# A change to a kernel

A Trainium2 kernel in Tile. Each change is traced through the code before it is run; then its result is given, and at the end why.

## The inputs

From the reference program:

~~~python
D_MODEL = 1024
BATCH = 1
SEQ = 512
DEPTH = 1
D_RNN = D_MODEL // 2
N_RNN_BLOCKS = 8
RNN_BLOCK = D_RNN // N_RNN_BLOCKS
CONV_WIDTH = 4
CONV_LEFT = 2
LRU_C = 8.0
N_ATTN_HEADS = 8
HEAD_DIM = 64
D_ATTN = N_ATTN_HEADS * HEAD_DIM
DILATED_PATTERNS = ((128, 1), (512, 4), (2048, 16))
Q_BLOCK = 128
N_BUCKETS = 32
MAX_DISTANCE = 1024
D_MIX = D_RNN + D_ATTN
D_IN = 2 * D_RNN + 3 * D_ATTN
D_FF = 4 * D_MODEL
EPS = 1e-6
NEG_INF = -1e30
kernel_name = "hybrid_rglru_dilated_attn_block"
_drawn_inputs = setup_inputs
def setup_inputs(seed: int = 0) -> dict:
    key = jax.random.key(seed)
    ks = jax.random.split(key, 24)
    f32 = jnp.float32
    def nrm(k, shape, s):
        return jax.random.normal(k, shape, f32) * s
    def gain(k, shape):
        return 1.0 + 0.02 * jax.random.normal(k, shape, f32)
    def lam(k):
        u = jax.random.uniform(k, (DEPTH, D_RNN), f32, minval=0.9, maxval=0.999)
        s = u ** (1.0 / LRU_C)
        return jnp.log(s) - jnp.log1p(-s)
    return {
        "x": jax.random.normal(ks[0], (BATCH, SEQ, D_MODEL), f32),
        "attn_norm_g": gain(ks[1], (DEPTH, D_MODEL)),
        "w_in": nrm(ks[2], (DEPTH, D_MODEL, D_IN), D_MODEL ** -0.5),
        "conv_w": nrm(ks[3], (DEPTH, CONV_WIDTH, D_RNN), CONV_WIDTH ** -0.5),
        "conv_b": nrm(ks[4], (DEPTH, D_RNN), 0.01),
        "lru_wa_fwd": nrm(ks[5], (DEPTH, N_RNN_BLOCKS, RNN_BLOCK, RNN_BLOCK), RNN_BLOCK ** -0.5),
        "lru_ba_fwd": nrm(ks[6], (DEPTH, D_RNN), 0.01),
        "lru_wx_fwd": nrm(ks[7], (DEPTH, N_RNN_BLOCKS, RNN_BLOCK, RNN_BLOCK), RNN_BLOCK ** -0.5),
        "lru_bx_fwd": nrm(ks[8], (DEPTH, D_RNN), 0.01),
        "lru_lam_fwd": lam(ks[9]),
        "lru_wa_bwd": nrm(ks[10], (DEPTH, N_RNN_BLOCKS, RNN_BLOCK, RNN_BLOCK), RNN_BLOCK ** -0.5),
        "lru_ba_bwd": nrm(ks[11], (DEPTH, D_RNN), 0.01),
        "lru_wx_bwd": nrm(ks[12], (DEPTH, N_RNN_BLOCKS, RNN_BLOCK, RNN_BLOCK), RNN_BLOCK ** -0.5),
        "lru_bx_bwd": nrm(ks[13], (DEPTH, D_RNN), 0.01),
        "lru_lam_bwd": lam(ks[14]),
        "rel_bias": nrm(ks[15], (N_BUCKETS, N_ATTN_HEADS), 0.5),
        "norm_rnn_g": gain(ks[16], (DEPTH, D_RNN)),
        "norm_attn_g": gain(ks[17], (DEPTH, D_ATTN)),
        "w_out": nrm(ks[18], (DEPTH, D_MIX, D_MODEL), D_MIX ** -0.5),
        "mlp_norm_g": gain(ks[19], (DEPTH, D_MODEL)),
        "w_up": nrm(ks[20], (DEPTH, D_MODEL, D_FF), D_MODEL ** -0.5),
        "w_down": nrm(ks[21], (DEPTH, D_FF, D_MODEL), D_FF ** -0.5),
        "final_norm_g": gain(ks[22], (D_MODEL,)),
    }
def setup_inputs(seed=0):
    import zlib
    import numpy as np
    out = dict(_drawn_inputs(seed))
    spreads = {}
    factors = {'lru_ba_fwd': 41.056,
     'lru_bx_fwd': 31.713,
     'lru_ba_bwd': 41.651,
     'lru_bx_bwd': 30.773,
     'norm_rnn_g': 74.933,
     'norm_attn_g': 79.315,
     'mlp_norm_g': 14.172,
     'final_norm_g': 22.615}
    for name, (base, spread) in spreads.items():
        noise = np.random.default_rng([zlib.crc32(name.encode()), seed]).standard_normal(out[name].shape)
        drawn = base * np.exp(spread * noise) if base else spread * noise
        out[name] = __import__('jax').numpy.asarray(drawn.astype(out[name].dtype))
    for name, factor in factors.items():
        out[name] = (out[name] * factor).astype(out[name].dtype)
    return out
~~~

## The kernel

This version passes the check below. Parts that the changes do not touch are left out, as marked.

~~~python
import math
from collections import deque
from contextlib import ExitStack
import numpy as np
import concourse.bass as bass
import concourse.tile as tile
from concourse import mybir
from concourse._compat import with_exitstack
from concourse.masks import make_identity
FT = mybir.dt.float32
FR = mybir.dt.float32r
AF = mybir.ActivationFunctionType
OP = mybir.AluOpType
P = 128
S = 512
D = 1024
KD = D // P
NH = 8
DH = 64
NBUCK = 32
MAXD = 1024
PATTERNS = ((128, 1), (512, 4), (2048, 16))
EPS = 1e-6
LRU_C = 8.0
NEG = -1e30
DFF = 4096
NF = DFF // P
PRE = 6
SC = (22, 23, 25, 27, 29, 31, 33, 35, 43, 45, 47, 49, 51, 53, 55, 57)
HF = NF // 2
NQ = HF // 4
TH = S // 2
VEC = {}
# ... lines 34 to 39 left out
NVEC = _o
NB3 = 3 * NBUCK + 1
STEPS = (
    "n0 n1 n2 4:11 4:t1 n3 4:t2 4:21 4:22 4:t3 8:11 8:t1 4:t4 8:t2 8:21 8:22 8:t3 12:11 12:t1 8:t4 12:t2 12:22 12:t3 12:21 12:t4",
    "0:11 0:t1 0:21 0:t2 0:22 0:t3 8:11 8:t1 0:t4 8:t2 8:21 8:22 8:t3 12:11 12:t1 8:t4 12:t2 12:21 12:22 12:t3 4:11 4:t1 12:t4 4:t2 4:22 4:t3 4:21 4:t4")
QUADS = ((4, 8, 12), (0, 8, 12, 4))
ON_ACT = {(h, f, k) for h in range(2) for f in QUADS[h] if (h, f) != (0, 4) for k in ("21", "22", "t3", "t4")}
def up_steps(h):
    return [("n", int(s[1:])) if s[0] == "n" else (s.split(":")[1], int(s.split(":")[0])) for s in STEPS[h].split()]
def up_quadrants(w, f):
    a = w[f:f + 4].reshape(2, 2, P, 2, S).transpose(3, 0, 2, 1, 4)
    w[f:f + 4] = a.reshape(4, P, 2 * S).copy()
# ... lines 52 to 55 left out
        half = window // (2 * dil)
# ... lines 57 to 72 left out
def bias_rows(a):
    b, last = a[:NBUCK], a[NBUCK:]
    return np.concatenate([b, b, last, np.zeros((NBUCK - 1, a.shape[1]), np.float32), last], axis=0)
@with_exitstack
def hybrid_kernel(ctx: ExitStack, tc, xw, xT, w_in, w_v, w_out, w_up, w_dn, gates, vecs, rel, onehot, fg, out):
    nc = tc.nc
    consts = ctx.enter_context(tc.tile_pool(name="consts", bufs=1))
    big = ctx.enter_context(tc.tile_pool(name="big", bufs=1))
    stream = ctx.enter_context(tc.tile_pool(name="stream", bufs=3))
    work = ctx.enter_context(tc.tile_pool(name="work", bufs=1))
    dram = ctx.enter_context(tc.tile_pool(name="dram", bufs=1, space=bass.MemoryType.DRAM))
    psum = ctx.enter_context(tc.tile_pool(name="psum", bufs=1, space=bass.MemoryType.PSUM))
    ctx.enter_context(tc.manual_schedule(engines={nc.tensor.engine, nc.scalar.engine, nc.vector.engine, nc.gpsimd.engine}))
    act = nc.scalar.activation
    stt = nc.vector.scalar_tensor_tensor
    NG = 48
    def g_(name, dt=FT, shape=(P, S)):
        return work.tile(list(shape), dt, name=name, tag="g", bufs=NG)
    def small(name, w):
        return work.tile([P, w], FT, name=name, tag="sm%d" % w, bufs=8)
    def ps_(name, tag):
        return psum.tile([P, S], FT, name=name, tag=tag, bufs={"pj": 4, "gs": 2, "et": 2}[tag])
    def f(t):
        return t.bitcast(FT)
    vt = consts.tile([P, NVEC], FT, name="vt")
    nc.scalar.dma_start(vt, vecs)
    def vec(n, i):
        return vt[:, VEC[n] + i:VEC[n] + i + 1]
    ones = consts.tile([P, P], FT, name="ones")
    nc.vector.memset(ones, 1.0)
    epsb = consts.tile([P, 1], FT, name="epsb")
    nc.vector.memset(epsb, EPS)
    ident = consts.tile([P, P], FT, name="ident")
    make_identity(nc, ident)
    mhalf = consts.tile([P, 4], FT, name="mhalf")
    nc.gpsimd.memset(mhalf, -0.5)
    warm = consts.tile([P, 1], FT, name="warm")
    act(warm, epsb, AF.Exp)
    pwarm = ps_("pwarm", "et")
    for _ in range(8):
        nc.tensor.matmul(pwarm[:, :P], lhsT=ones, rhs=ones, start=True, stop=True)
    def softplus_consts():
        ts, tt = nc.gpsimd.tensor_scalar, nc.gpsimd.tensor_tensor
        lam = vt[:, VEC["lam"]:VEC["lam"] + 8]
        e8, sp, z, z2, pl = [small(n, 8) for n in ("e8", "sp8", "z8", "z28", "pl8")]
        cneg = consts.tile([P, 8], FT, name="cneg")
        chalf = consts.tile([P, 8], FT, name="chalf")
        stt(e8, lam, -1.0, lam, op0=OP.mult, op1=OP.max)
        nc.vector.tensor_scalar(sp, lam, -1.0, 0.0, op0=OP.mult, op1=OP.max)
        yield
        act(e8, e8, AF.Exp, scale=-1.0)
        yield
        nc.vector.tensor_scalar(z, e8, 2.0, None, op0=OP.add)
        nc.vector.reciprocal(z, z)
        tt(z, z, e8, op=OP.mult)
        tt(z2, z, z, op=OP.mult)
        ts(pl, z2, 1.0 / 19, 1.0 / 17, op0=OP.mult, op1=OP.add)
        for c in (15, 13, 11, 9, 7, 5, 3, 1):
            if c == 7:
                yield
            tt(pl, pl, z2, op=OP.mult)
            ts(pl, pl, 1.0 / c, None, op0=OP.add)
        tt(pl, pl, z, op=OP.mult)
        ts(pl, pl, 2.0, None, op0=OP.mult)
        tt(sp, pl, sp, op=OP.add)
        ts(cneg, sp, -LRU_C, None, op0=OP.mult)
        ts(chalf, sp, 0.5 * LRU_C, None, op0=OP.mult)
        yield cneg, chalf
    spc = softplus_consts()
    next(spc)
    chunks = []
    chunks.extend([None] * 3)
    chunks.append(w_in[3])
    for kp in range(4):
        chunks.append(w_v[kp])
    for ct in range(4, 8):
        chunks.append(w_in[ct])
    for p in range(4):
        chunks.append(w_in[12 + p])
        chunks.append(w_in[8 + p])
    for h in range(2):
        for c in range(4):
            chunks.append(w_out[h, c])
    cu, cq, cd_ = {}, {}, []
    for h in range(2):
        for kind, f0 in up_steps(h):
            if kind == "n":
                cu[h, f0] = len(chunks)
                chunks.append(w_up[h * HF + f0])
            else:
                cq[h, f0, kind] = len(chunks)
                chunks.append((h, kind, f0, "u"))
        cd_.append(len(chunks))
        for a, b in (("11", "s1"), ("s2", "22"), ("s3", "21")):
            for q in range(NQ):
                chunks.extend([(h, a, q), (h, b, q)])
        chunks.extend([(h, "s4", q) for q in range(NQ)])
    C_V, C_G, C_QK, C_WO, C_UP = 4, 8, 12, 20, 28
    raws, splits = {}, {}
    st = {"rc": 0}
    def ublock(h, b, f):
        return w_up[h * HF + f + {"11": 0, "12": 1, "21": 2, "22": 3}[b]]
    def source(c):
        if not isinstance(c, tuple):
            return c
        return ublock(*c[:3]) if len(c) == 4 else wblock(*c)
    def wblock(h, b, q):
        return w_dn[h, int(b[1]) - 1, (int(b[0]) - 1) * NQ + q]
    plain = deque(i for i, c in enumerate(chunks) if c is not None and not (isinstance(c, tuple) and c[1][0] in "st"))
    def emit_dma():
        if plain:
            i = plain.popleft()
            r = stream.tile([P, 1024], FT, name="wraw", tag="wraw", bufs=3)
            nc.sync.dma_start(r, source(chunks[i]))
            raws[i] = r
    held, swap = {}, {}
    for (h, f0, kind), i in cq.items():
        if kind == "11" and (h, f0) != (0, 4):
            swap[i], swap[i + 1] = i + 1, i
    def conv_hi(i):
        if i < len(chunks):
            i = swap.get(i, i)
            hi = stream.tile([P, 1024], FR, name="whi", tag="whi", bufs=4)
            act(hi, raws[i], AF.Copy)
            splits[i] = (hi,)
    def conv_lo(i):
        if i < len(chunks):
            i = swap.get(i, i)
            r = raws.pop(i)
            lo = stream.tile([P, 1024], FR, name="wlo", tag="wlo", bufs=4)
            nc.vector.tensor_tensor(lo, r, f(splits[i][0]), op=OP.subtract)
            splits[i] += (lo,)
            c = chunks[i]
            if isinstance(c, tuple) and len(c) == 4:
                h, kind, f0 = c[:3]
                if kind == "t1" and cq[h, f0, "t2"] not in raws:
                    nc.gpsimd.dma_start(r, ublock(h, "22", f0), accum_op=OP.add)
                    raws[cq[h, f0, "t2"]] = r
                elif kind == "22":
                    t = raws[cq[h, f0, "t3"]]
                    nc.vector.tensor_tensor(t, t, r, op=OP.add)
                elif kind in ("t2", "21"):
                    held[kind] = r
                    if len(held) == 2:
                        t = held.pop("t2")
                        nc.vector.tensor_tensor(t, t, held.pop("21"), op=OP.add)
                        raws[cq[h, f0, "t4"]] = t
                        emit_dma()
                if kind in ("11", "22"):
                    emit_dma()
            elif isinstance(c, tuple) and c[1][0] == "s":
                nxt = {"s1": ("s2", "22"), "s2": ("s4", "21")}.get(c[1])
                if nxt:
                    nc.gpsimd.dma_start(r, wblock(c[0], nxt[1], c[2]), accum_op=OP.add)
                    raws[cd_[c[0]] + {"s2": 2 * NQ + 2 * c[2], "s4": 6 * NQ + c[2]}[nxt[0]]] = r
            else:
                emit_dma()
    def feed(c, k):
        if k == 2:
            conv_hi(c + 3)
        elif k == 4:
            conv_lo(c + 3)
    def feed_q(c, k):
        if k == 1:
            conv_hi(c + 3)
        elif k == 5:
            conv_lo(c + 3)
    def mm3(o, a, b, first, last, on=False):
        nc.tensor.matmul(o, lhsT=a[0], rhs=b[0], start=bool(first), stop=False, skip_group_check=on)
        nc.tensor.matmul(o, lhsT=a[0], rhs=b[1], start=False, stop=False, skip_group_check=on)
        nc.tensor.matmul(o, lhsT=a[1], rhs=b[0], start=False, stop=bool(last), skip_group_check=on)
    gwr = {}
    def gate_load(t):
        gwr[t] = g_("gwr", shape=(P, 4 * DH))
        nc.sync.dma_start(gwr[t], gates[t])
    h_hi = big.tile([P, KD, S], FR, name="h_hi", tag="bigA")
    h_lo = big.tile([P, KD, S], FR, name="h_lo", tag="bigB")
    XW = S + 3 * P
    xwt, w3 = [], []
    for k in range(KD):
        if 4 <= k < 7:
            xwt.append(stream.tile([P, 1024], FT, name="wraw", tag="wraw", bufs=3)[:, :XW])
        else:
            xwt.append(work.tile([P, 1024], FT, name="tw", tag="tw", bufs=4)[:, :XW])
        if k == 0:
            nc.sync.dma_start(xwt[0][:, :S], xw[0][:, :S])
            nc.sync.dma_start(xwt[0][:, S:], xw[0][:, S:])
        else:
            nc.sync.dma_start(xwt[k], xw[k])
    sqx = {}
    def cvx(k):
        x, w = xwt[k][:, :S], xwt[k][:, S:]
        act(h_hi[:, k, :], x, AF.Copy, scale=vec("ag", k))
        hi, lo = g_("w3h", FR), g_("w3l", FR)
        if k == 0:
            nc.vector.tensor_copy(hi[:, :3 * P], w)
        else:
            act(hi[:, :3 * P], w, AF.Copy)
        stt(h_lo[:, k, :], x, vec("ag", k), f(h_hi)[:, k, :], op0=OP.mult, op1=OP.subtract)
        nc.vector.tensor_tensor(lo[:, :3 * P], w, f(hi)[:, :3 * P], op=OP.subtract)
        w3.append((hi, lo))
    def sq(k):
        sqx[k] = g_("sqx")
        act(sqx[k], xwt[k][:, :S], AF.Square)
    def addsq(k):
        nc.vector.tensor_tensor(sqx[0], sqx[0], sqx.pop(k), op=OP.add)
    cvx(0)
    next(spc)
    sq(0)
    next(spc)
    for k in range(1, KD):
        cvx(k)
        sq(k)
        if k >= 2:
            addsq(k - 1)
    emit_dma()
    for t in range(4):
        gate_load(t)
    emit_dma()
    addsq(7)
    emit_dma()
    def hk(k):
        return (h_hi[:, k, :], h_lo[:, k, :])
    def wk(c, k):
        if c < 3:
            return tuple(t[:, c * P:(c + 1) * P] for t in w3[k])
        hi, lo = splits[c]
        return (hi[:, k * P:(k + 1) * P], lo[:, k * P:(k + 1) * P])
    def fan(t, c, n, w):
        base = t[:, c:c + 1]
        return bass.AP(tensor=base.tensor, offset=base.offset, ap=[base.ap[0]] + ([[1, n]] if n > 1 else []) + [[0, w]])
    def rows_of(cols, tag):
        pr = ps_("prow", tag)
        for tt in range(4):
            nc.tensor.transpose(pr[:, tt * P:(tt + 1) * P], cols(tt), ident)
        return pr
    def rstd_cols(ssc, n):
        v = small("rv", 4)
        nc.vector.tensor_scalar(v, ssc, 1.0 / n, EPS, op0=OP.mult, op1=OP.add)
        r = consts.tile([P, 4], FT, name="rcol_%d" % st["rc"])
        st["rc"] += 1
        nc.gpsimd.tensor_tensor(r, v, mhalf, op=OP.pow)
        return r
    def row_tile(cols, tag):
        pr = rows_of(lambda tt: fan(cols, tt, 1, P), tag)
        r = g_("rrow")
        act(r, pr, AF.Copy)
        return r
    def col_sums(ss, tag):
        pc = ps_("pcs", tag)
        for tt in range(4):
            nc.tensor.matmul(pc[:, tt:tt + 1], lhsT=ss[:, tt * P:(tt + 1) * P], rhs=ones[:, 0:1], start=True, stop=True)
        return pc[:, 0:4]
# ... lines 326 to 336 left out
    relt = consts.tile([NB3, P], FT, name="relt")
    oht = [work.tile([NB3, S], FT, name="oht", tag="g", bufs=NG) for _ in range(2)]
    nbd = dram.tile([NH, 2 * S], FT, name="nbd")
    ohr = []
    relr = consts.tile([NB3, P], FR, name="relr")
    def bias_round(i):
        if i == 0:
            r = slice(NBUCK, 2 * NBUCK)
            nc.vector.tensor_copy(relr, relt)
            nc.vector.tensor_tensor(relr[r], relt[r], f(relr)[r], op=OP.subtract)
        t = work.tile([NB3, S], FR, name="ohr", tag="g", bufs=NG)
        ohr.append(t)
        r = slice(3 * NBUCK, NB3)
        nc.vector.tensor_copy(t, oht[i])
        nc.vector.tensor_tensor(t[r], oht[i][r], f(t)[r], op=OP.subtract)
    def bias_prep():
        for i in range(2):
            pbz = ps_("pbias", "pj")
            nc.tensor.matmul(pbz, lhsT=relr, rhs=ohr[i], start=True, stop=True)
            nbs = g_("nbs", shape=(NH, S))
            nc.vector.tensor_scalar(nbs, pbz[0:NH, :], -1.0, None, op0=OP.mult)
            nc.scalar.dma_start(nbd[:, i * S:(i + 1) * S], nbs)
    tws = {}
    def load_tw(h):
        t = work.tile([P, 1024], FT, name="tw", tag="tw", bufs=4)[:, :896]
        ap = bass.AP(tensor=nbd.tensor, offset=nbd.offset + h * 2 * S, ap=[[1, P], [1, 896]])
        nc.sync.dma_start(t, ap)
        tws[h] = t
    halves = (slice(0, 64), slice(64, 128))
    xc, gt, gact = {}, {}, {}
    xrt = {}
    def conv_a(t, pp):
        xr = g_("xr")
        nc.vector.tensor_tensor(xr, pp, rstd, op=OP.mult)
        c = g_("xc")
        act(c, xr, AF.Identity, scale=vec("w2", t), bias=vec("cb", t))
        xrt[t], xc[t] = xr, c
    def conv_b(t):
        xr, c = xrt.pop(t), xc[t]
        stt(c[:, 2:], xr[:, :S - 2], vec("w0", t), c[:, 2:], op0=OP.mult, op1=OP.add)
        stt(c[:, 1:], xr[:, :S - 1], vec("w1", t), c[:, 1:], op0=OP.mult, op1=OP.add)
        stt(c[:, :S - 1], xr[:, 1:], vec("w3", t), c[:, :S - 1], op0=OP.mult, op1=OP.add)
        xcs[t] = swapped("xcs", c)
    xcs = {}
    def swapped(name, t):
        o = g_(name)
        for b in range(2):
            nc.sync.dma_start(o[halves[1 - b]], t[halves[b]])
        return o
    def lru_gates(t):
        pg = [ps_("pg", "pj") for _ in range(4)]
        for j in range(2):
            for d in range(2):
                for b in range(2):
                    c = slice((2 * d + j) * DH, (2 * d + j + 1) * DH)
                    nc.tensor.matmul(pg[2 * d + j][halves[b ^ d]], lhsT=gwr[t][halves[b], c], rhs=xc[t][halves[b]], start=True, stop=True)
        for m in (0, 2, 1, 3):
            gact[t, m] = g_("ga")
            act(gact[t, m], pg[m], AF.Sigmoid, bias=vec(("ba0", "bx0", "ba1", "bx1")[m], t))
    def lru_x(t):
        for m, x in ((1, xc[t]), (3, xcs.pop(t))):
            o = gact[t, m]
            nc.vector.tensor_tensor(o, o, x, op=OP.mult)
        del gwr[t], xc[t]
    lru_a, lru_t = {}, {}
    def lru_exp(t):
        for d in range(2):
            r = gact[t, 2 * d]
            a = g_("la")
            act(a, r, AF.Exp, scale=cneg[:, d * 4 + t:d * 4 + t + 1])
            act(r, r, AF.Tanh, scale=chalf[:, d * 4 + t:d * 4 + t + 1])
            lru_a[t, d] = a
    def lru_sqrt(t):
        for d in range(2):
            act(gact[t, 2 * d], gact[t, 2 * d], AF.Sqrt)
    def lru_gelu(t):
        act(gt[t], gt[t], AF.Gelu_apprx_tanh)
    def scan_ops(t):
        hs = []
        def one(d):
            def pre():
                r, ix, a = gact[t, 2 * d], gact.pop((t, 2 * d + 1)), lru_a[t, d]
                stt(r, a, 1.0, r, op0=OP.add, op1=OP.mult)
                nc.vector.tensor_tensor(ix, ix, r, op=OP.mult)
                hs.append(ix)
            def run():
                r, ix, a = gact.pop((t, 2 * d)), hs.pop(), lru_a.pop((t, d))
                if d == 0:
                    nc.vector.tensor_tensor_scan(r, a, ix, 0.0, op0=OP.mult, op1=OP.add)
                else:
                    nc.vector.tensor_tensor_scan(r[:, ::-1], a[:, ::-1], ix[:, ::-1], 0.0, op0=OP.mult, op1=OP.add)
                hs.append(r)
            return [pre, run]
        ops = one(0)
        p1, r1 = one(1)
        def pre1():
            keep = hs.pop()
            p1()
            hs.append(keep)
            hs[0], hs[1] = hs[1], hs[0]
        def keep_hs():
            r1()
            hs[1] = swapped("hs", hs[1])
            scanned[t] = hs
        return ops + [pre1, keep_hs]
    scanned = {}
    def scan_ops_end(t):
        def both():
            hs, g = scanned.pop(t), gt.pop(t)
            nc.vector.tensor_tensor(hs[0], hs[0], hs[1], op=OP.add)
            nc.vector.tensor_tensor(g, g, hs[0], op=OP.mult)
            yrnn[t] = g
        return both
    ycat = {}
    ssy = {}
    pend = {}
    def y_sq(y, half):
        pend[half] = g_("ysq")
        act(pend[half], y, AF.Square)
    def y_add(half):
        q = pend.pop(half)
        if half in ssy:
            nc.vector.tensor_tensor(ssy[half], ssy[half], q, op=OP.add)
        else:
            ssy[half] = q
    def y_hi(k, y):
        ycat[k] = (g_("yh", FR), g_("yl", FR))
        act(ycat[k][0], y, AF.Copy, scale=vec("yg", k))
    def y_lo(k, y):
        hi, lo = ycat[k]
        stt(lo, y, vec("yg", k), f(hi), op0=OP.mult, op1=OP.subtract)
    yrnn = {}
    rr = {}
    rc = {}
    def rnn_cols():
        rc[0] = rstd_cols(col_sums(ssy[0], "et"), S)
    def rnn_rows():
        rr[0] = row_tile(rc[0], "et")
    def proj_thunks(c, tag, done):
        o = {}
        def mk(k):
            def run():
                if k == 0:
                    o["p"] = ps_("pp", tag)
                mm3(o["p"], wk(c, k), hk(k), k == 0, k == KD - 1)
                feed(c, k)
                if k == KD - 1:
                    done(o["p"])
            return run
        return [mk(k) for k in range(KD)]
    def gate_evac(t, p):
        g = g_("gt")
        nc.vector.tensor_tensor(g, p, rstd, op=OP.mult)
        gt[t] = g
    def weave(main, sub, first, step):
        for n, th in enumerate(main):
            th()
            if sub and n >= first and (n - first) % step == 0:
                sub.popleft()()
    pxr[3] = ps_("pxr", "pj")
    def xmm(ks):
        for k in ks:
            mm3(pxr[3], wk(3, k), hk(k), k == 0, k == KD - 1)
    for i in (3, 4, 5):
        conv_hi(i)
    for i in (3, 4, 5):
        conv_lo(i)
    xmm((0,))
    rstd = row_tile(rcol, "et")
    conv_a(0, pxr[0])
    conv_a(1, pxr[1])
    cneg, chalf = next(spc)
    nc.gpsimd.dma_start(relt, rel)
    for i in range(2):
        nc.gpsimd.dma_start(oht[i], onehot[:, i * S:(i + 1) * S])
    xmm((1, 2, 3, 4))
    conv_b(0)
    conv_a(2, pxr[2])
    xmm((5, 6))
    conv_b(1)
    conv_hi(6)
    xmm((7,))
    conv_a(3, pxr[3])
    scans = deque()
    def lru_hooks(n):
        if n in (9, 10, 13, 14):
            lru_x({9: 0, 10: 1, 13: 2, 14: 3}[n])
        if n in (13, 14, 20, 21):
            lru_exp({13: 0, 14: 1, 20: 2, 21: 3}[n])
        if n in (17, 19, 28, 29):
            t = {17: 0, 19: 1, 28: 2, 29: 3}[n]
            lru_sqrt(t)
            scans.extend(scan_ops(t)[:4])
        if n in SC:
            scans.popleft()()
    GATES = {2: 0, 5: 1, 9: 2, 12: 3}
    pv = {}
    vtag = {0: "et", 2: "gs", 3: "gs", 1: "et"}
    steps = [(k, tt) for k in range(KD) for tt in (0, 2, 3, 1)]
    for n, (k, tt) in enumerate(steps):
        c = C_V + k // 2
        if k == 0:
            pv[tt] = ps_("pv", vtag[tt])
        hi, lo = splits[c]
        sl = slice((k % 2) * S, (k % 2 + 1) * S)
        tsl = slice(tt * P, (tt + 1) * P)
        mm3(pv[tt], (h_hi[:, k, tsl], h_lo[:, k, tsl]), (hi[:, sl], lo[:, sl]), k == 0, k == KD - 1)
        if n >= 16:
            feed(c, n % 8)
        if n in GATES:
            lru_gates(GATES[n])
        if n == 2:
            conv_b(2)
        if n == 6:
            conv_b(3)
            conv_lo(6)
        if n == 7:
            conv_hi(7)
            conv_lo(7)
        if n in (7, 9):
            bias_round((n - 7) // 2)
        if n == 12:
            conv_hi(8)
            conv_lo(8)
        lru_hooks(n)
        if n == 20:
# ... lines 563 to 565 left out
    vs = big.tile([P, 4, S], FT, name="vs", tag="bigC")
    last = [scan_ops_end(t) for t in range(4)]
    def gate_done(t):
        def run(p):
            gate_evac(t, p)
        return run
    gsteps = [th for t in range(4) for th in proj_thunks(C_G + t, "pj", gate_done(t))]
    for n, th in enumerate(gsteps):
        th()
        lru_hooks(32 + n)
        if n in (19, 21, 27, 29):
            tt = {19: 0, 21: 2, 27: 3, 29: 1}[n]
            act(vs[:, tt, :], pv[tt], AF.Copy, scale=rcol[:, tt:tt + 1])
    raw, sp = {}, {}
    def q_evac(p, pp):
        t = raw[p, 0] = g_("qraw")
        stt(t[:, ::-1], pp, -(DH ** -0.5), rstd, op0=OP.mult, op1=OP.mult)
    def k_evac(p, pp):
        t = raw[p, 1] = g_("kraw")
        nc.vector.tensor_tensor(t, pp, rstd, op=OP.mult)
    def s_hi(p, is_k, e):
        t = sp[p, is_k, "h", e] = g_("kh" if is_k else "qs", FR)
        own, other = halves[e], halves[1 - e]
        act(t[own], raw[p, is_k][own], AF.Copy)
        if is_k:
            nc.sync.dma_start(f(t)[other], f(t)[own])
    def s_lo(p, is_k, e):
        hi = sp[p, is_k, "h", e]
        own, other = halves[e], halves[1 - e]
        if is_k:
            t = sp[p, 1, "l", e] = g_("kl", FR)
            nc.vector.tensor_tensor(t[own], raw[p, 1][own], f(hi)[own], op=OP.subtract)
            nc.sync.dma_start(f(t)[other], f(t)[own])
        else:
            nc.vector.tensor_tensor(hi[other], raw[p, 0][own], f(hi)[own], op=OP.subtract)
        if e == 1:
            del raw[p, is_k]
    et, en, zs = {}, {}, {}
    psq = {}
    def att_s(p, qt):
        c0 = P * qt
        psq[p] = [ps_("ps", "gs") for _ in range(2)]
        for e in range(2):
            if p == 0:
                r = halves[e]
                nc.tensor.matmul(psq[p][e], lhsT=raw[p, 0][r, c0:c0 + P], rhs=raw[p, 1][r, :], start=True, stop=True)
            else:
                q = sp[p, 0, "h", e][:, c0:c0 + P]
                nc.tensor.matmul(psq[p][e], lhsT=q, rhs=sp[p, 1, "h", e], start=True, stop=False)
                nc.tensor.matmul(psq[p][e], lhsT=q, rhs=sp[p, 1, "l", e], start=False, stop=True)
    def att_e(p, qt):
        if qt == 0:
            en[2 * p], en[2 * p + 1] = [], []
            zs[p] = small("zz", 8)
        pss = psq.pop(p)
        c0 = P * qt
        for e in range(2):
            h = 2 * p + e
            t = g_("e")
            mn = small("mn", 1)
            nc.vector.tensor_tensor_reduce(t, pss[e], tws[h][:, c0:c0 + S], 1.0, 3.0e38, OP.add, OP.min, mn)
            act(t, t, AF.Exp, scale=-1.0, bias=mn, accum_out=zs[p][:, 2 * qt + e:2 * qt + e + 1])
            en[h].append(t)
        if qt == 3:
            if p:
                for e in range(2):
                    del sp[p, 0, "h", e], sp[p, 1, "h", e], sp[p, 1, "l", e]
            else:
                del raw[0, 0], raw[0, 1]
            del tws[2 * p], tws[2 * p + 1]
    def att_t(h, jt):
        pt = ps_("pt", "et")
        for qt in range(4):
            nc.tensor.transpose(pt[:, qt * P:(qt + 1) * P], en[h][qt][:, jt * P:(jt + 1) * P], ident)
        t = g_("ett")
        act(t, pt, AF.Copy)
        et[h, jt] = t
        if jt == 3:
            del en[h]
    pav, zrow, rzbs, y_rest = {}, {}, {}, {}
    def att_z(p):
        rz = small("rz", 8)
        nc.vector.reciprocal(rz, zs.pop(p))
        rzb = g_("rzb")
        nc.vector.tensor_copy(rzb, fan(rz, 0, 8, DH))
        rzbs[p] = rzb
    def att_r(p):
        rzb = rzbs.pop(p)
        pr = rows_of(lambda tt: rzb[:, tt * P:(tt + 1) * P], "et")
        zrow[p] = g_("zrow")
        act(zrow[p], pr, AF.Copy)
    def att_y(p):
        y_lo(4 + p, y_rest.pop(p))
        y_add(1)
    def att_av(p, jts):
        if 0 in jts:
            pav[p] = ps_("pav", "pj")
        for jt in jts:
            for e in range(2):
                a = slice(64 * e, 64 * e + 64)
                h = 2 * p + e
                nc.tensor.matmul(pav[p][a, :], lhsT=vs[:, jt, h * DH:(h + 1) * DH], rhs=et.pop((h, jt)),
                                 start=jt == 0, stop=jt == 3)
        if 3 in jts:
            y = g_("yp")
            nc.vector.tensor_tensor(y[:, ::-1], pav.pop(p), zrow.pop(p), op=OP.mult)
            y_sq(y, 1)
            y_hi(4 + p, y)
            y_rest[p] = y
    def q_thunks(p, is_k, tag="pj"):
        c = C_QK + 2 * p + 1 - is_k
        o = {}
        def mk(k):
            def run():
                if k == 0:
                    o["p"] = ps_("pqk", tag)
                mm3(o["p"], wk(c, k), hk(k), k == 0, k == KD - 1)
                feed_q(c, k)
                if k == KD - 1:
                    (k_evac if is_k else q_evac)(p, o["p"])
            return run
        return [mk(k) for k in range(KD)]
    x1 = {}
    def wok(c, j, k):
        hi, lo = splits[c]
        sl = slice((j * 4 + k) * P, (j * 4 + k + 1) * P)
        return hi[:, sl], lo[:, sl]
    def wo_thunks(half, c2):
        c = C_WO + half * 4 + c2
        o = {}
        def mk(j, k):
            def run():
                if k == 0:
                    o["p"] = ps_("pwo", "pj")
                mm3(o["p"], wok(c, j, k), ycat[half * 4 + k], k == 0, k == 3)
                feed_q(c, 4 * j + k)
                if k == 3:
                    cc = 2 * c2 + j
                    t = g_("wot")
                    nc.vector.tensor_tensor(t, o["p"], rr[0], op=OP.mult)
                    nc.vector.tensor_tensor(x1[cc], x1[cc], t, op=OP.add)
            return run
        return [mk(j, k) for j in range(2) for k in range(4)]
    for n, th in enumerate(q_thunks(0, 1) + q_thunks(0, 0)):
        th()
        if n % 4 == 0:
            lru_gelu(n // 4)
    fillers = deque()
    def fill(n):
        for _ in range(n):
            if fillers and fillers[0] is None:
                fillers.popleft()
                load_x()
            if fillers:
                fillers.popleft()()
    for p in range(1, 4):
        fillers.extend(q_thunks(p, 1) + q_thunks(p, 0))
    fillers.append(None)
    for c2 in range(4):
        fillers.extend(wo_thunks(0, c2))
    def load_x():
        xb = big.tile([P, KD, S], FT, name="x1", tag="bigA")
        for cc in range(KD):
            x1[cc] = xb[:, cc, :]
            nc.sync.dma_start(x1[cc], xT[cc])
    def rnn_end(t):
        last[t]()
    def rnn_sq(t):
        y_sq(yrnn[t], 0)
    def hi(t):
        return lambda: y_hi(t, yrnn[t])
    def lo(t):
        return lambda: y_lo(t, yrnn.pop(t))
    def end(t):
        return lambda: rnn_end(t)
    def sq_(t):
        return lambda: rnn_sq(t)
    def add():
        y_add(0)
    plan = {(0, 0, 2): [sq_(0), add], (0, 0, 3): [end(1)],
            (0, 1, 1): [sq_(1)],
            (0, 2, 3): [add],
            (1, 0, 2): [end(2)],
            (1, 1, 0): [sq_(2)], (1, 1, 2): [end(3)], (1, 1, 4): [add],
            (1, 3, 0): [sq_(3)], (1, 3, 2): [hi(0)], (1, 3, 3): [add, hi(1)], (2, 0, 2): [rnn_cols],
            (2, 0, 0): [lo(0), lo(1)], (2, 0, 4): [hi(2)],
            (2, 1, 1): [rnn_rows], (2, 1, 2): [hi(3)], (2, 1, 4): [lo(2)], (2, 2, 3): [lo(3)]}
    for i in range(3):
        for key, (is_k, fn, e) in {(0, 2): (1, s_hi, 0), (0, 3): (1, s_hi, 1), (1, 0): (1, s_lo, 0), (1, 1): (1, s_lo, 1),
                                   (2, 2): (0, s_hi, 0), (2, 3): (0, s_hi, 1), (3, 0): (0, s_lo, 0), (3, 1): (0, s_lo, 1)}.items():
            plan.setdefault((i,) + key, []).append(lambda fn=fn, a=(i + 1, is_k, e): fn(*a))
    def beside(*key):
        for e in plan.pop(key, ()):
            e()
    for n in range(PRE):
        fill(1)
    assert not scans
    rnn_end(0)
    for i in range(5):
        for u in range(4):
            if i < 4:
                att_s(i, u)
                if u == 0 and i < 3:
                    load_tw(2 * i + 2)
                if u == 2 and i < 3:
                    load_tw(2 * i + 3)
            if i >= 1:
                att_t(2 * i - 2, u)
                att_t(2 * i - 1, u)
            if i < 4:
                att_e(i, u)
            if u == 0 and i >= 1:
                att_z(i - 1)
            if u == 0 and i >= 2:
                att_av(i - 2, range(4))
            beside(i, u, 0)
            fill(1)
            beside(i, u, 1)
            fill(1)
            if u == 1 and i >= 1:
                att_r(i - 1)
            if u == 0 and i >= 2:
                att_y(i - 2)
            beside(i, u, 2)
            fill(1)
            beside(i, u, 3)
            fill(1)
            beside(i, u, 4)
    fill(8)
    assert not fillers and not plan
    def load_t(half, n, f0):
        t = work.tile([P, 1024], FT, name="tw", tag="tw", bufs=4)
        nc.sync.dma_start(t, ublock(half, "12", f0))
        for b in {"t1": ("11",), "t2": ("11", "22"), "t3": ()}[n]:
            nc.gpsimd.dma_start(t, ublock(half, b, f0), accum_op=OP.add)
        raws[cq[half, f0, n]] = t
    h2h = big.tile([P, KD, S], FR, name="h2h", tag="bigB")
    h2l = big.tile([P, KD, S], FR, name="h2l", tag="bigC")
    pw = {}
    tags = ["gs", "gs", "pj", "pj", "pj", "pj", "et", "et"]
    def wo_b(cc, k):
        c = C_WO + 4 + cc // 2
        if k == 0:
            pw[cc] = ps_("pwo", tags[cc])
        mm3(pw[cc], wok(c, cc % 2, k), ycat[4 + k], k == 0, k == 3)
    def wo_x(cc):
        t = g_("wot")
        nc.vector.tensor_tensor(t, pw[cc], rr[1], op=OP.mult)
        nc.vector.tensor_tensor(x1[cc], x1[cc], t, op=OP.add)
        act(h2h[:, cc, :], x1[cc], AF.Copy, scale=vec("mg", cc))
    def wo_l(cc):
        stt(h2l[:, cc, :], x1[cc], vec("mg", cc), f(h2h)[:, cc, :], op0=OP.mult, op1=OP.subtract)
    c = C_WO + 4
    wo_b(0, 0)
    wo_b(0, 1)
    conv_hi(c + 3)
    att_av(3, range(4))
    att_y(3)
    wo_b(0, 2)
    for k in range(3):
        wo_b(1, k)
    wo_b(2, 0)
    conv_lo(c + 3)
    cs = col_sums(ssy[1], "et")
    rc1 = rstd_cols(cs, S)
    wo_b(2, 1)
    wo_b(2, 2)
    wo_b(0, 3)
    wo_b(1, 3)
    rr[1] = row_tile(rc1, "et")
    conv_hi(c + 4)
    wo_b(2, 3)
    wo_x(0)
    wo_x(1)
    conv_lo(c + 4)
    wo_l(0)
    for n in ("t1", "t2"):
        load_t(0, n, 4)
    for k in range(4):
        wo_b(3, k)
    wo_x(2)
    wo_l(1)
    conv_hi(c + 5)
    wo_x(3)
    wo_l(2)
    for k in range(4):
        wo_b(4, k)
    conv_lo(c + 5)
    wo_x(4)
    wo_l(3)
    for k in range(4):
        wo_b(5, k)
    conv_hi(c + 6)
    wo_x(5)
    conv_lo(c + 6)
    wo_l(4)
    for k in range(4):
        wo_b(6, k)
    wo_x(6)
    wo_l(5)
    load_t(0, "t3", 4)
    for k in range(4):
        wo_b(7, k)
    wo_x(7)
    wo_l(6)
    wo_l(7)
    x1n, ssn = {}, {}
    for tt in range(4):
        for n in range(2):
            x1n[tt, n] = None
    r2 = {}
    def x1_transpose(tt, n):
        pt = ps_("pxt", "pj")
        for j in range(4):
            nc.tensor.transpose(pt[:, j * P:(j + 1) * P], x1[4 * n + j][:, tt * P:(tt + 1) * P], ident)
        t = g_("x1n")
        act(t, pt, AF.Copy)
        x1n[tt, n] = t
        s = small("ssn", 1)
        scr = g_("scr")
        act(scr, t, AF.Square, accum_out=s)
        ssn[tt, n] = s
        if n == 1:
            r = consts.tile([P, 1], FT, name="r2_%d" % tt)
            nc.vector.tensor_tensor(r, ssn[tt, 0], s, op=OP.add)
            nc.vector.tensor_scalar(r, r, 1.0 / D, EPS, op0=OP.mult, op1=OP.add)
            nc.vector.reciprocal(r, r)
            r2[tt] = r
    rb, opa, opsplit, opdone = {}, {}, {}, set()
    def h2k(k):
        return (h2h[:, k, :], h2l[:, k, :])
    def up_pair(q):
# ... lines 898 to 902 left out
        for n in ("s1", "s2", "s3", "22"):
            opa[n, p] = g_("as")
        a11, a21, a12, a22 = rb[p, 0], rb.pop((p, 1)), rb[q, 0], rb[q, 1]
        e, s2, s3, s4 = [opa[n, p] for n in ("s1", "s2", "s3", "22")]
        def end():
            stt(s4, s2, -1.0, a12, op0=OP.mult, op1=OP.subtract)
            opdone.add(p)
        opq.append(lambda: nc.vector.tensor_tensor(e, a22, a21, op=OP.subtract))
        opq.append(lambda: stt(s2, a11, -1.0, e, op0=OP.mult, op1=OP.subtract))
        opq.append(lambda: nc.vector.tensor_tensor(s3, a11, a21, op=OP.subtract))
        opq.append(end)
    opq = deque()
    def op_next():
        if opq:
            opq.popleft()()
    rb_done = set()
    def up_evac(ff, p):
        q, c = ff // 2, slice((ff % 2) * TH, (ff % 2 + 1) * TH)
        for t in range(2):
            if (q, t) not in rb:
                rb[q, t] = g_("a")
            act(rb[q, t][:, c], p[:, t * TH:(t + 1) * TH], AF.Relu)
        if ff % 2:
            for t in range(2):
                nc.vector.tensor_tensor(rb[q, t], rb[q, t], rb[q, t], op=OP.mult)
                rb_done.add((q, t))
            up_pair(q)
    SUMS = ("t1", "t2", "t3", "22")
    hsd = [dram.tile([P, 1024], FT, name="hsd%d" % i) for i in range(4)]
    hsum, hsp = {}, {}
    nmg = consts.tile([P, KD], FT, name="nmg")
    left, right = slice(0, TH), slice(TH, S)
    def h_sums(k):
# ... lines 936 to 941 left out
        t = g_("hm")
        act(t, x1[k], AF.Copy, scale=vec("mg", k))
        e, s2, s3, s4 = [hsum[n, m][:, c] for n in SUMS]
        stt(e, x1[k + 4][:, right], vec("mg", k + 4), t[:, right], op0=OP.mult, op1=OP.subtract)
# ... lines 946 to 951 left out
    HSEQ = [(n, m) for n in ("t1", "t2", "22", "t3") for m in range(2)]
    HJ = 20
    def h_load(i):
        n, m = HSEQ[i]
        if i == 6:
            st["hs"] = big.tile([P, 2, S], FT, name="hs", tag="bigA")
        hsum[n, m] = st["hs"][:, i - 6, :] if i >= 6 else g_("hs")
        nc.sync.dma_start(hsum[n, m], hsd[SUMS.index(n)][:, m * S:(m + 1) * S])
    def h_hi(n, m):
        hsp[n, m] = (g_("hh", FR), g_("hl", FR))
        act(hsp[n, m][0], hsum[n, m], AF.Copy)
    def h_lo(n, m):
        nc.vector.tensor_tensor(hsp[n, m][1], hsum.pop((n, m)), f(hsp[n, m][0]), op=OP.subtract)
    def h_part(kind, k):
        if kind in SUMS:
            c = slice((k % 2) * TH, (k % 2 + 1) * TH)
            return [x[:, c] for x in hsp[kind, k // 2]]
        k, c = {"11": (k, left), "21": (k + 4, left), "t4": (k + 4, right)}[kind]
        return [x[:, k, c] for x in (h2h, h2l)]
    pend_sq = deque()
    def quad_evac(kind, f0, bank, keep, on_act):
        q = f0 // 2
        a, b, c = bank["a"], bank.get("b"), bank.get("c")
        if kind in ("11", "t1", "t2"):
            keep[kind] = g_("v")
            act(keep[kind], c if kind == "t1" else a, AF.Copy)
            return
        key = {"t3": (q + 1, 1), "21": (q, 0), "t4": (q, 1), "22": (q + 1, 0)}.get(kind)
        if key is None:
            return
# ... lines 982 to 984 left out
        else:
            x, y = {"t3": (keep.get("t1"), a), "21": (keep.get("11"), b), "22": (keep.get("t2"), c)}[kind]
            nc.vector.tensor_tensor(r, x, y, op=OP.add)
        def squared():
            if kind == "t4" and on_act:
                act(r, r, AF.Square)
            elif kind == "t4":
                nc.vector.tensor_tensor(r, r, r, op=OP.mult)
            elif on_act:
                act(r, r, AF.Relu, scale=1.0 if kind == "21" else -1.0)
                act(r, r, AF.Square)
            else:
                stt(r, r, 0.0, r, op0=OP.max if kind == "21" else OP.min, op1=OP.mult)
# ... lines 998 to 1000 left out
        if on_act:
            pend_sq.append((st["step"] - (kind == "t4"), squared))
        else:
            squared()
    def a_parts(w, q):
        return {"11": lambda: rb[q, 0], "21": lambda: rb[q + HF // 4, 0], "s4": lambda: rb[q + HF // 4, 1]}.get(w, lambda: opa[w, q])()
    def a_hi(w, q):
        if w == "s1":
            t = work.tile([P, 1024], FR, name="tw", tag="tw", bufs=4)
            hi, lo = t[:, :S], t[:, S:]
        else:
            hi, lo = g_("ah", FR), g_("al", FR)
        act(hi, a_parts(w, q), AF.Copy)
        opsplit[w, q] = (hi, lo)
    def a_lo(w, q):
        hi, lo = opsplit[w, q]
        nc.vector.tensor_tensor(lo, a_parts(w, q), f(hi), op=OP.subtract)
        if w in ("s1", "s2", "s3", "22"):
            del opa[w, q]
        elif w == "11":
            del rb[q, 0]
        elif w == "21":
            del rb[q + HF // 4, 0]
        else:
            del rb[q + HF // 4, 1]
    sso, xf = {}, {}
    def fin_half(tt, n):
        s = small("sso", 1)
        scr = g_("scr")
        act(scr, x1n[tt, n], AF.Square, accum_out=s)
        sso[tt, n] = s
    def fin(tt):
        r = small("rf", 1)
        nc.vector.tensor_tensor(r, sso[tt, 0], sso[tt, 1], op=OP.add)
        act(r, r, AF.Sqrt, scale=1.0 / D, bias=epsb)
        nc.vector.reciprocal(r, r)
        o = g_("ot")
        act(o, xf[tt], AF.Copy, scale=r)
        nc.scalar.dma_start(out[tt * P:(tt + 1) * P, S:], o)
        o = g_("ot")
        stt(o, x1n[tt, 0], r, fgt[0], op0=OP.mult, op1=OP.mult)
        nc.sync.dma_start(out[tt * P:(tt + 1) * P, 0:S], o)
    def fin_last(tt, p):
        x, sa, sb, b = x1n[tt, 0], small("sso", 1), small("sso", 1), small("rf", 1)
        left, right = slice(0, TH), slice(TH, S)
        stt(x[:, left], p[:, left], r2[tt], x[:, left], op0=OP.mult, op1=OP.add)
        act(g_("scr")[:, left], x[:, left], AF.Square, accum_out=sa)
        stt(x[:, right], p[:, right], r2[tt], x[:, right], op0=OP.mult, op1=OP.add)
        nc.vector.tensor_tensor_reduce(g_("scr")[:, right], x[:, right], x[:, right], 1.0, 0.0, OP.mult, OP.add, sb)
# ... lines 1050 to 1053 left out
        o = g_("ot")
        act(o, xf[tt], AF.Copy, scale=r)
        nc.scalar.dma_start(out[tt * P:(tt + 1) * P, S:], o)
        o = g_("ot")
# ... lines 1058 to 1060 left out
    def fin_other(tt):
        fin_half(tt, 1)
        if tt == 3:
            act(sso[3, 1], sso[3, 1], AF.Identity, scale=1.0 / D, bias=epsb)
        xf[tt] = g_("xf")
        nc.vector.tensor_tensor(xf[tt], x1n[tt, 1], fgt[1], op=OP.mult)
    def load_s1(half, ts, qs=range(NQ)):
        for q in qs:
            t = ts[:, q, :]
            nc.sync.dma_start(t, wblock(half, "11", q))
            nc.gpsimd.dma_start(t, wblock(half, "12", q), accum_op=OP.add)
            raws[cd_[half] + 2 * q + 1] = t
    def load_s3(half, q):
        t = work.tile([P, 1024], FT, name="tw", tag="tw", bufs=4)
        nc.sync.dma_start(t, wblock(half, "12", q))
        nc.gpsimd.dma_start(t, wblock(half, "22", q), accum_op=OP.add)
        raws[cd_[half] + 4 * NQ + 2 * q] = t
    ts = None
    nr2 = {}
    for half in range(2):
        c0, cd = cu.get((half, 0)), cd_[half]
        rb_done.clear()
        opdone.clear()
        seq = chunks[cd:cd + 7 * NQ]
        todo = deque((w, q) for _, w, q in seq)
        start = 0
        if half == 0:
# ... lines 1088 to 1108 left out
        def scale_neg():
            nonlocal ts
            ts = big.tile([P, NQ, 1024], FT, name="ts", tag="bigA")
            for tt in range(4):
                nr2[tt] = consts.tile([P, 1], FT, name="nr2_%d" % tt)
                nc.vector.tensor_scalar(nr2[tt], r2[tt], -1.0, None, op0=OP.mult)
        def next_a():
            if todo and todo[0][1] in ready:
                a_hi(*todo[0])
                a_lo(*todo.popleft())
        def up_tile(ff, late=()):
            p = ps_("pu", "pj")
# ... lines 1121 to 1132 left out
        def up_step(kind, f0, late):
            bank, keep = banks.setdefault(f0, {}), keeps.setdefault(f0, {})
            x = {"t1": "c", "22": "c", "21": "b"}.get(kind, "a")
            if x not in bank:
                bank[x] = ps_("pu", {"a": "gs", "b": "pj", "c": "et"}[x])
            c = cq[half, f0, kind]
            hi, lo = splits[c]
            for n in range(8):
# ... lines 1141 to 1145 left out
                if n == 3 and pend_sq and pend_sq[0][0] < st["step"] - 1:
                    pend_sq.popleft()[1]()
                if (f0, kind, n) in late:
                    late[f0, kind, n]()
# ... lines 1150 to 1154 left out
        def split_h(n, m):
            def run():
                h_hi(n, m)
                h_lo(n, m)
            return run
        def xt(tt, n):
            return lambda: x1_transpose(tt, n)
        def load_1(q):
            def run():
                nonlocal ts
                if half == 1 and q == 0:
                    ts = big.tile([P, NQ, 1024], FT, name="ts", tag="bigA")
                load_s1(half, ts, (q,))
            return run
# ... lines 1169 to 1184 left out
        for kind, f0 in up_steps(half)[start:]:
            ready = set(opdone)
            st["step"] = st.get("step", 0) + 1
            if kind == "n":
                up_tile(f0, late)
            else:
                up_step(kind, f0, late)
        while pend_sq:
            pend_sq.popleft()[1]()
        while opq:
            op_next()
        def add(src, i, tt, n):
            g = 2 * i + tt
            stt(x1n[g, n], src, (nr2 if n == 1 else r2)[g], x1n[g, n], op0=OP.mult, op1=OP.add)
# ... lines 1199 to 1218 left out
        def dmm(j, dst, tt, k2):
            _, w, q = seq[j]
            hi, lo = splits[cd + j]
            sl = slice(k2 * S, (k2 + 1) * S)
            ah, al = opsplit[w, q]
            tsl = slice(k2 * TH + tt * P, k2 * TH + (tt + 1) * P)
            mm3(dst[tt], (ah[:, tsl], al[:, tsl]), (hi[:, sl], lo[:, sl]), q == 0 and k2 == 0 and w in ("11", "s1", "21"), q == NQ - 1 and k2 == 1, True)
        def dfeed(j, m):
            if m == 0:
                conv_hi(cd + j + 3)
            elif m == 1:
                conv_lo(cd + j + 3)
            elif m == 2 and todo:
                a_hi(*todo[0])
            elif m == 3 and todo:
                a_lo(*todo.popleft())
        dtag = {"11": "gs", "s1": "et", "21": "pj"}
        dst = {}
# ... lines 1237 to 1289 left out
def kernel(**inputs):
# ... lines 1291 to 1295 left out
    def cols(v):
        return v.reshape(-1, P).T
# ... lines 1298 to 1312 left out
    def other(v):
        return v.reshape(4, 2, DH)[:, ::-1].reshape(-1)
# ... lines 1315 to 1328 left out
    for n, arr in arrs.items():
        feed["in_%s_dram" % n] = arr
        args.append(nc.dram_tensor("in_%s_dram" % n, arr.shape, mybir.dt.from_np(arr.dtype),
                                   kind="ExternalInput").ap())
    args.append(nc.dram_tensor("out_0_dram", (S, D), FT, kind="ExternalOutput").ap())
# ... lines 1334 to 1338 left out
~~~

## The check

Each version is built for the chip and then run in the instruction-level simulator with its race detector on. The run must end, and the outputs must be finite and agree with the reference within bounds. A version can fail by a data race, a semaphore race, a deadlock, NaN or inf, wrong values, a read of memory that it has not written, or a refusal by the build. The simulator fills memory that was never written with NaN and refuses most reads of bytes that still belong to an earlier tile. Tile gives a tile its slot at its first write; tiles of one tag take their slots in the order in which the code first writes them, while other ready work may be reordered; a deadlock over slots is found when the kernel is built. The race detector takes semaphore waits and drains, with what follows from them, as order. Queue order serves between TensorE's matmuls and transposes, except in the row-tile case below; on another engine it does not order a compute instruction's write after an earlier compute instruction's read, whatever the distance. It also counts as data races, when nothing orders them, two engines on one PSUM bank and 32-partition quadrant, reads included; two matmuls from different row tiles of one tiling mode into one bank and quadrant; and two Pool instructions in which different Q7 cores both read or both write the same 16 partitions, the cores being counted from each operand's start partition. A wait on an engine's compute instruction covers its earlier compute instructions. Most reads of SBUF or PSUM bytes last written under another tensor's name are refused, padding included.

## Change 1, to the kernel above

~~~diff
--- before.py
+++ after.py
@@ -451,10 +451,11 @@
     ssy = {}
     pend = {}
     def y_sq(y, half):
-        pend[half] = g_("ysq")
-        act(pend[half], y, AF.Square)
+        t = g_("ysq")
+        act(t, y, AF.Square)
+        pend.setdefault(half, deque()).append(t)
     def y_add(half):
-        q = pend.pop(half)
+        q = pend[half].popleft()
         if half in ssy:
             nc.vector.tensor_tensor(ssy[half], ssy[half], q, op=OP.add)
         else:
@@ -761,6 +762,7 @@
         fill(1)
     assert not scans
     rnn_end(0)
+    AVS = {3: (0, 1), 4: (2,)}
     for i in range(5):
         for u in range(4):
             if i < 4:
@@ -776,16 +778,18 @@
                 att_e(i, u)
             if u == 0 and i >= 1:
                 att_z(i - 1)
-            if u == 0 and i >= 2:
-                att_av(i - 2, range(4))
+            if u == 0:
+                for p in AVS.get(i, ()):
+                    att_av(p, range(4))
             beside(i, u, 0)
             fill(1)
             beside(i, u, 1)
             fill(1)
             if u == 1 and i >= 1:
                 att_r(i - 1)
-            if u == 0 and i >= 2:
-                att_y(i - 2)
+            if u == 0:
+                for p in AVS.get(i, ()):
+                    att_y(p)
             beside(i, u, 2)
             fill(1)
             beside(i, u, 3)
~~~

### Trace

1. The hunks, in order.
- Hunk 1, `y_sq`/`y_add`: `pend[half]` becomes a deque of "ysq" tiles (tag "g", `bufs=NG` = 48). Python bookkeeping only.
- Hunk 2: new table `AVS = {3: (0, 1), 4: (2,)}`.
- Hunk 3: `att_av(p, range(4))` and `att_y(p)` follow `AVS`. Pair 0 moves from i=2 to i=3; pairs 1 and 2 stay at i=3 and i=4. Touched: "ett", "zrow", "yp", "ysq", "yh", "yl" (tag "g"), "pav" (PSUM tag "pj", 4 slots), `ssy[1]`, `ycat[4]`.

2. Does the deque pair squares and adds rightly? Half 0 in plan order: `sq_(0), add` at (0,0,2); `sq_(1)` (0,1,1), `add` (0,2,3); `sq_(2)` (1,1,0), `add` (1,1,4); `sq_(3)` (1,3,0), `add` (1,3,3). The deque never holds more than one. Half 1 at i=3, u=0: two pushes, then `att_y(0)` pops square 0 into `ssy[1]`, and `att_y(1)` adds square 1. The sum keeps its old order.

3. Are the operands of `att_av(0)` present at (3,0)? `et[0,jt]`, `et[1,jt]` come from `att_t` at i=1, u=0..3, and `zrow[0]` from `att_r(0)` at (1,1). `zrow[1]` comes at (2,1). Outside `att_av` and `att_y`, `ycat[4]` is first read by `wo_b(0, 0)` after the loop, and `ssy[1]` by `col_sums` there. Every key is set before it is popped and every tile is written before it is read.

4. PSUM "pj" at (3,0). Fillers: 48 q/k thunks and 32 wo thunks, 80 in all. `PRE` takes 6, each u takes 4: 6+16·3 = 54 by the start of i=3. The last 80−6−80 would be negative, so the deque empties at 6+16·4+10, inside i=4, and `fill(8)` finds nothing. Thunks 49–54 are `wo_thunks(0,0)` j=0 k=0..3 and j=1 k=0,1. One "pwo" is open, and pav0 and pav1 join it: 3 of 4 slots. Each pav is freed by the vector multiply into `y` written straight after its matmuls. No PSUM cycle.

5. Is the pav write legal? `pav[p][a, :]` puts e=0 on partitions 0–63 and e=1 on 64–127, each `start=jt == 0`. The Trainium skill, "PSUM — Partial Sum Buffer", states that a first matmul clears bits only over its bank and the quadrants it writes. The two groups use different quadrants, and pav0 and pav1 are separate tiles, hence separate banks.

6. Tag "g" pressure. The eight "ett" tiles of pair 0 and `zrow[0]` (9 tiles) now live through all of i=2, while "yp", "ysq", "yh", "yl" of pair 0 are not yet made. The four engines run under `tc.manual_schedule`, so the count follows code order. A tile whose last reader comes later in code than the write needing a slot cannot give its slot, if that reader is on the write's engine, one of these four, or waits on that write.

7. Live "g" tiles entering (2,0), new version.
- `rstd`: 1 (read by `q_evac(3)` at thunk 48, reached in (2,2): 38 done by i=2, 46 after u=1).
- `gt`/`yrnn` 0..3: 4. `ssy[0]`: 1.
- `ycat[0]`, `ycat[1]`: `y_hi` creates both names, but `yl` gets its slot at `lo`. 2 "yh" so far.
- `en[2]`, `en[3]`: 8.
- `et` pair 0: 8; `zrow[0]`: 1.
- `sp` of pair 2: kh×2, kl×2, qs×2 = 6.
- `raw`: k of pair 3 is thunks 33–40, not yet evacuated: 0.
Total 31.

8. (2,0): `att_t` +2 (33); `att_e` +2 (35); `rzb` +1 (36). `lo(0), lo(1)`: +2 "yl", −2 `yrnn` (36, briefly 37). Thunk 40: `kraw` +1 (37). (2,0,2): `rnn_cols` frees `ssy[0]` (36); `s_hi` k e=0 +1 (37); e=1 +1 (38); `hi(2)` +1 (39).

9. (2,1): ett +2 (41), e +2 (43). The `en` tiles of heads 2,3 stay until `jt == 3`. (2,1,0) `s_lo` k e=0: kl +1 (44). (2,1,1): `rnn_rows` rrow +1 (45), kl +1 (46), `kraw` freed (45). `att_r(1)`: zrow +1, rzb −1 (45, briefly 46). `hi(3)` +1 (46). `lo(2)`: +1 −1 (46, briefly 47).

10. (2,2): `att_t(2,2)`, `att_t(3,2)` +2 (48). `att_e(2,2)` writes `t = g_("e")`: the 49th. Which live tile can be released before it?
- `en[2]`, `en[3]`: read by transposes at (2,3).
- `en[4]`, `en[5]`: read at i=3.
- `et` pairs 0 and 1, both zrows: read at (3,0).
- `sp` pair 2: read by `att_s(2,3)`; `sp` pair 3 k tiles at i=3.
- `rstd`: read by the vector `q_evac(3)`, behind `att_e` on the vector queue.
- `yrnn[3]`: `lo(3)` at (2,2,3), vector, later.
- `ycat`, `rr[0]`: wo thunks from 49.
Recount at that point: rstd 1, yrnn 1, ycat 7 (yh0–3, yl0–2), rr 1, en pair 1 8, en pair 2 4, et 8+6, zrow 2, sp2 6, sp3 4 = 48. Agrees.

11. Cross-check against the passing version's peak, which must be at most 48. There the 9 tiles of step 6 are gone, and yh4, yl4, `ssy[1]` are live: 48−9+3 = 42 at the same point. Continuing: e +2 (44), qraw +1 (45), rstd −1 (44), qs +1 (45), `lo(3)` even, qs +1 (46). (2,3): `att_s` frees sp2 −6 after its matmuls (40). The old peak is about 46–47, under 48 and close to it, so the count fits the constant. The new version needs six more there, about 52.

12. Could TensorE run ahead and free slots? `att_s(2,3)` and `att_t(·,3)` would free tiles without the vector engine's next write. In TensorE order they sit after the (2,2) fillers, thunks 47–50. Thunk 47 (q, k=6) and 48 need chunk splits converted earlier; thunks 49–50 need `ycat[0]`, `ycat[1]` and a "pj" slot, all available. But `att_s(2,3)` takes two "ps" tiles of tag "gs" (2 slots), still held by `psq` of (2,2), whose reader is the blocked `tensor_tensor_reduce` in `att_e(2,2)`. TensorE stops there, before `att_t(·,3)`. The cycle: the "e" write needs a "g" slot, the slot needs `att_s(2,3)`, which needs a "gs" slot, which needs the "e" write.

13. Omitted lines 326–336 and 563–565 may hold further "g" tiles or define `rstd`-related ones; they can only add to the count.

14. Forecast. Values, PSUM use and read-before-write close in steps 2–5. The "g" tag needs more than 48 live slots at (2,2), and steps 10 and 12 show a circular wait in the fixed order. A deadlock over slots is expected, found when the kernel is built.

Verdict before the run: it deadlocks (chance of passing: 7 in 100).

### Result

The version deadlocked.

~~~text
DeadlockException: Deadlock detected!
Tile tw_2048 (needed by I-2049, InstDMACopy from kernel.py::802) is waiting for a slot of tag 'tw' (without tag= or offset=, a tile's tag is its name) of pool 'work' (bufs=4); all of that tag's slots are held by tw_1112, tw_1234, tw_1340, tw_1480.
Tile e_1496 (needed by I-1498, InstCustomDveAnt from kernel.py::627) is waiting for a slot of tag 'g' of pool 'work' (bufs=48); all of that tag's slots are held by e_1129, e_1133, e_1186, e_1190, e_1250, e_1254, e_1299, e_1303, e_1357, e_1361, e_1426, e_1430, ett_1119, ett_1126, ett_1177, ett_1184, ett_1241, ett_1248, ett_1290, ett_1297, ett_1347, ett_1354, ett_1417, ett_1424, ett_1487, ett_1494, gt_863, kh_1151, kh_1158, kh_1388, kh_1395, kl_1196, kl_1202, kl_1434, kl_1447, qs_1266, qs_1272, rrow_1445, rrow_341, yh_1317, yh_1324, yh_1403, yh_1460, yl_1318, yl_1325, yl_1404, zrow_1213, zrow_14 [cut]
Tile wraw_1583 (needed by I-1584, InstDMACopy from kernel.py::186) is waiting for a slot of tag 'wraw' (without tag= or offset=, a tile's tag is its name) of pool 'stream' (bufs=3); all of that tag's slots are held by wraw_1225, wraw_1332, wraw_1471.
Tile ps_1535 (needed by I-1537, InstMatmult from kernel.py::615) is waiting for a slot of tag 'gs' of pool 'psum' (bufs=2); all of that tag's slots are held by ps_1474, ps_1475.
Tile ts_2831 (needed by I-2903, InstDMACopy from kernel.py::1074) is waiting for a slot of tag 'bigA' of pool 'big' (bufs=1); all of that tag's slots are held by x1_1514.
If the tiles on a line above must be live at the same time, raise bufs= for their tag or give some of them another tag.
  line 1338, in kernel: with _tile.TileContext(nc) as tc:
~~~

## Trying a fix

Steps 10 and 12 found this fault. The uncut 46 names and the cut `zrow_14` plus `gt_863` counted in them fit 48 holders: 12 "e", 14 "ett". `e_1496` waits for "g", `ps_1535` for "gs". Running `att_av(0, range(3))` at i=2 releases six "ett"; jt 3 and the evacuation stay at i=3.

~~~diff
--- before.py
+++ after.py
@@ -781,5 +781,7 @@
             if u == 0:
                 for p in AVS.get(i, ()):
-                    att_av(p, range(4))
+                    att_av(p, range(4) if p else (3,))
+                if i == 2:
+                    att_av(0, range(3))
             beside(i, u, 0)
             fill(1)
~~~

At (2,2) 42 "g" tiles are live before the two "e" writes, not 48, and about 47 at the brief peak of `lo(3)`, as in the passing version. The other waits hang on this cycle. `pav[0]` now holds one of four "pj" banks through i=2, beside at most two "pqk" or "pwo" tiles; its start and stop stay on jt 0 and 3. The thin margin at the peak is the main risk. Chance of passing: 90 in 100.

The patched version passed the check.

The run confirms that the build finds no deadlock and that the outputs agree; nothing was run on a chip. The patch cures the fault. It gives up part of the change: six of pair 0's eight product matmuls return to i=2, with a "pj" slot held until i=3. "uncut 46 names" is false: 47 are whole, `gt_863` among them. For "about 47", a recount gives 46 at `lo(3)`. That the other waits "hang on this cycle" fits the pass.

## Why change 1 failed

The rule for taking a slot comes from the check: a tile gets its slot at its first write. A slot passes on only after the last access to its tile, which for the 48 holders here is their last reader. Tag "g" has `NG = 48` slots.

Before the change, `att_av(0)` at i=2 was the last reader of nine tiles, and with `att_y(0)` it left three in their place. That left room for both "e" writes of `att_e(2,2)`, so the vector engine could go on to release the "gs" tiles for `att_s(2,3)`.

On a chip. The build stops while the instructions are being ordered, so no program exists and nothing reaches a chip.

The trace in hindsight. Step 10 decided it: its 48 holders match the message's list kind by kind, with `rstd` and `rr[0]` as the two "rrow" tiles and `yrnn[3]` as the one "gt" tile. Step 12 found the "gs" edge that closes the circle. One detail of step 9 is false: at `att_r(1)` the count need not touch 46, since the transposes are the last readers of `rzb` and come before the `zrow` write. The total of 48 is unaffected.

Step 6 took `tc.manual_schedule` to fix each engine's order to code order without a printed definition; the message agrees with that. Step 13's doubt about the left-out lines is settled for this point: all 48 holders come from printed code. Step 11's "old peak" covers only u=2 and u=3 of i=2. The failing version never ran, so it did not test steps 2–5. The patched version did run, with the deque and with pair 0 evacuated at i=3, and its values agreed.

To carry over. When a change delays the last reader of tiles in a shared tag under a manual schedule, count the live tiles write by write against `bufs` over the lengthened span. Where the count passes `bufs`, check whether each instruction that would free a slot waits on the blocked write, either because it comes later in the same engine's order or because it, or an instruction ahead of it on its engine, needs data that is written, or a slot (here PSUM "gs") that is released, only after the blocked write.
